# A change to a kernel

A Trainium2 kernel in raw Bass for eight cores. Each change is traced through the code before it is run; then its result is given, and at the end why.

## The inputs

From the reference program:

~~~python
D_MODEL = 2048
BATCH = 4
SEQ = 2048
DEPTH = 1
DEC_BATCH = 128
DEC_SEQ = 1
PAST_LEN = 16384
GLA_HEADS = 4
GLA_DK = 128
GLA_DV = 256
GLA_QK = GLA_HEADS * GLA_DK
GLA_V = GLA_HEADS * GLA_DV
GLA_GATE_RANK = 16
GLA_GATE_NORM = 16.0
RET_HEADS = 4
RET_DK = 256
RET_DV = 256
RET_QK = RET_HEADS * RET_DK
RET_V = RET_HEADS * RET_DV
ROPE_BASE = 10000.0
CHUNK = 64
EPS = 1e-6
D_FF = -(-8 * D_MODEL // (3 * 256)) * 256
SPLITS = (GLA_QK, GLA_QK, GLA_V, GLA_GATE_RANK, GLA_V, RET_QK, RET_QK, RET_V, RET_V, 2 * D_MODEL)
IN_WIDTH = sum(SPLITS)
def setup_inputs(seed: int = 0) -> dict:
    key = jax.random.key(seed)
    ks = jax.random.split(key, 20)
    nrm = lambda k, shape, s: jax.random.normal(k, shape, jnp.float32) * s
    gain = lambda k, shape: 1.0 + 0.01 * jax.random.normal(k, shape, jnp.float32)
    return {
        "x_prompt": nrm(ks[0], (BATCH, SEQ, D_MODEL), 1.0),
        "x_sample": nrm(ks[1], (DEC_BATCH, DEC_SEQ, D_MODEL), 1.0),
        "state_gla": nrm(ks[2], (DEPTH, DEC_BATCH, GLA_HEADS, GLA_DK, GLA_DV), 0.5),
        "state_ret": nrm(ks[3], (DEPTH, DEC_BATCH, RET_HEADS, RET_DK, RET_DV), 0.5),
        "norm_mix": gain(ks[4], (DEPTH, D_MODEL)),
        "w_in": nrm(ks[5], (DEPTH, D_MODEL, IN_WIDTH), D_MODEL ** -0.5),
        "w_gla_gate_up": nrm(ks[6], (DEPTH, GLA_GATE_RANK, GLA_QK), GLA_GATE_RANK ** -0.5),
        "b_gla_gate": nrm(ks[7], (DEPTH, GLA_QK), 0.1),
        "gla_norm_w": gain(ks[8], (DEPTH, GLA_DV)),
        "w_gla_up": nrm(ks[9], (DEPTH, GLA_V, D_MODEL), GLA_V ** -0.5),
        "ret_norm_w": gain(ks[10], (DEPTH, RET_DV)),
        "w_ret_up": nrm(ks[11], (DEPTH, RET_V, D_MODEL), RET_V ** -0.5),
        "w_out": nrm(ks[12], (DEPTH, D_MODEL, D_MODEL), D_MODEL ** -0.5),
        "norm_ffn": gain(ks[13], (DEPTH, D_MODEL)),
        "w_ffn_gate": nrm(ks[14], (DEPTH, D_MODEL, D_FF), D_MODEL ** -0.5),
        "w_ffn_up": nrm(ks[15], (DEPTH, D_MODEL, D_FF), D_MODEL ** -0.5),
        "w_ffn_down": nrm(ks[16], (DEPTH, D_FF, D_MODEL), D_FF ** -0.5),
        "norm_final": gain(ks[17], (D_MODEL,)),
    }
~~~

## The kernel

This version passes the check below. Parts that the changes do not touch are left out, as marked.

~~~python
import contextlib
import math
import numpy as np
import concourse.bass as bass
import concourse.mybir as mybir
from concourse.bass_utils import run_bass_kernel_spmd
F32 = mybir.dt.float32
BF16 = mybir.dt.bfloat16
AF = mybir.ActivationFunctionType
ALU = mybir.AluOpType
D = 2048
KT = 16
NS = 16
T_OWN = 1040
T_PRE = 1024
DFF = 5632
QA, KA, VA, GD, GA, QB, KB, VB, GB, MG = 0, 512, 1024, 2048, 2064, 3088, 4112, 5136, 6160, 7184
# ... lines 18 to 29 stand in the diff
        self.eng = eng
        self.seen = {}
    def wait_ge(self, sem, value):
        if value > self.seen.get(sem.name, 0):
            self.seen[sem.name] = value
            self.eng.wait_ge(sem, value)
class Count:
    def __init__(self, sem):
        self.sem = sem
        self.n = 0
    def mark(self, ins):
        ins.then_inc(self.sem, 1)
        self.n += 1
        return self.n
class GroupTable:
    def __init__(self):
        self.no, self.bank, self.use = {}, {}, {}
        self.used = [0] * 8
        self.rot = 0
    def add(self, key, banks):
        b = banks[self.rot % len(banks)]
        self.rot += 1
        self.no[key], self.bank[key], self.use[key] = len(self.no), b, self.used[b]
        self.used[b] += 1
class SlabTable:
    def __init__(self):
        self.slot, self.due, self.before, self.last = {}, {}, {}, {}
        self.order = []
        self.count = [0] * 4
        self.holder = [None] * 4
    def add(self, key, pieces):
# ... lines 61 to 65 left out
def unit_order(k):
# ... lines 67 to 83 left out
    done = 0
    for i, item in enumerate(dense):
# ... lines 86 to 88 left out
        done = upto
    if k % 8 == 7:
        out += steps_of(k)
    return out
def steps_of(k):
    p = UNITS[k][0]
    att = [("att", k, c, s) for c in range(8) for s in ((0, 1, 2) if p else (1, 2))]
    smp = [("smp", k, j) for j in range(NS + 4)] if p else []
    out = []
# ... lines 98 to 103 stand in the diff
    three, eight = (0, 1, 2), tuple(range(8))
    def slab(key, pieces):
        st.add(key, pieces)
        return key
    def group(key, banks, *slabs):
        gt.add(key, banks)
        for s in slabs:
            st.last[s] = gt.no[key]
# ... lines 112 to 146 left out
    for nt in range(16):
        slab(("MA", nt), 2)
        slab(("MU", nt), 2)
        for b in range(3):
            for q in ("ga", "gb"):
                group(("M", nt, b, q), eight, ("MA", nt))
            for q in ("ua", "ub"):
# ... lines 154 to 169 stand in the diff
            slab(("FU", f, j), 1)
            for q in range(2 if j < 5 else 1):
                for b in range(3):
                    group(("FG", f, j, q, b), eight, ("FG", f, j))
# ... lines 174 to 190 stand in the diff
    def din(n, s):
# ... lines 192 to 205 stand in the diff
    A = es.enter_context(nc.sbuf_tensor("arena", [128, NA], F32))
    AB = A.bitcast(BF16)
    ps = [es.enter_context(nc.psum_tensor("ps%d" % i, [128, 512], F32)) for i in range(8)]
    def Fv(off, n):
        return A[:, off // 4: off // 4 + n]
    def Hv(off, n):
        return AB[:, off // 2: off // 2 + n]
# ... lines 213 to 215 left out
    O_SML = 39424
    O_ONES = 40448
    O_GDT = 40960
    O_HT = 43072
    R0 = 76352
    W = R0 + 12288
# ... lines 222 to 230 left out
    O_OSTS = W + 73728
    O_ATM = [W + 73984 + i * 256 for i in range(2)]
    O_KTK = [W + 74496 + i * 512 for i in range(2)]
    O_U = [W + 75520 + i * 2048 for i in range(2)]
    O_ON = [W + 79616, W + 80128, W + 88320]
    O_OSB = [W + 80640, W + 81664, W + 88832]
    O_JNK2 = W + 82688
# ... lines 238 to 247 stand in the diff
    CMASK = CST[:, C_CM:C_CM + 128]
    IDB = Hv(O_IDB, 128)
    WGU = Hv(O_WGU, 512)
    SML = Fv(O_SML, 256)
    NEGB = SML[:, 0:4]; EPSC = SML[:, 4:5]; LNQ = SML[:, 5:6]
    SC = [SML[:, 16 + i * 8: 24 + i * 8] for i in range(10)]
    ELAST = [SML[:, 96 + 8 * i: 104 + 8 * i] for i in range(3)]
    EGS = [SML[:, 128 + 16 * i: 144 + 16 * i] for i in range(3)]
    ONES = Fv(O_ONES, 128)
    GDT = Hv(O_GDT, T_OWN)
    HT = Hv(O_HT, 16 * T_OWN).rearrange("p (k t) -> p k t", k=16)
    OT = Hv(O_OT, 16 * T_OWN).rearrange("p (k t) -> p k t", k=16)
    MT = Hv(O_MT, 16 * T_OWN).rearrange("p (k t) -> p k t", k=16)
# ... lines 261 to 267 stand in the diff
    S2 = [Fv(o, 9 * 256).rearrange("p (c e) -> p c e", c=9) for o in O_S2]
    SCR = [Fv(o, T_OWN) for o in O_SCR]
    SBF = Hv(O_SBF, 512)
    S0 = [Fv(o, 256) for o in O_S0]
    SN = [Fv(o, 256) for o in O_SN]
    SNB = [Hv(o, 256) for o in O_SNB]
    VM = [Hv(o, 256) for o in O_VM]
    KST = Hv(O_KST, 256)
    OSTS = Fv(O_OSTS, 32)
    ATM = [Hv(o, 128) for o in O_ATM]
    KTK = [Hv(o, 256) for o in O_KTK]
    U = [Fv(o, 512) for o in O_U]
    ON = [Hv(o, 256) for o in O_ON]
# ... lines 281 to 291 stand in the diff
    n_rot, n_e, n_o = len(rot_no), len(e_no), len(o_no)
    S = {}
    def sem(name):
# ... lines 295 to 303 stand in the diff
    state_out = sem("state_out"); y_out = sem("y_out")
    gemm_done = sem("gemm_done")
    emptied = [sem("emptied%d" % i) for i in range(8)]
    consts_ready = sem("consts_ready")
    x_rstd = sem("x_rstd"); xn_ready = sem("xn_ready")
    scores_done = sem("scores_done"); mask_done = sem("mask_done"); o_done = sem("o_done")
    ktr_done = sem("ktr_done"); ktk_ready = sem("ktk_ready"); kv_done = sem("kv_done")
    u_ready = sem("u_ready"); state_ready = sem("state_ready"); sbf_ready = sem("sbf_ready")
    osb_ready = sem("osb_ready"); mean_ready = sem("mean_ready"); ssq_ready = sem("ssq_ready")
    rstd_ready = sem("rstd_ready"); on_ready = sem("on_ready"); ont_done = sem("ont_done"); ot_ready = sem("ot_ready")
    rot_ready = sem("rot_ready"); cs_used = sem("cs_used")
    cumsum_ready = sem("cumsum_ready"); e_log = sem("e_log"); e_ready = sem("e_ready")
# ... lines 316 to 322 stand in the diff
    def own_no(k, c):
        return 8 * (k - 8) + c
    def smp_no(k, t, dt):
        p, br, h = UNITS[k]
        q = k - 8
        return (16 * 2 * q if q <= 4 else 128 + 16 * (q - 4)) + (2 * t + dt if br else t)
    def sbf_no(k, c):
# ... lines 330 to 345 left out
    def _(pe):
        w = Waits(pe)
        def begin(key):
            w.wait_ge(emptied[gt.bank[key]], gt.use[key])
            return ps[gt.bank[key]]
# ... lines 351 to 353 left out
        def emptied_of(key):
            w.wait_ge(emptied[gt.bank[key]], gt.use[key] + 1)
        def transposes(p, t, i):
            t0, t1 = TILES[min(p, 1)][t]
            n = t1 - t0
            xn = (XN if p < 2 else XN2)[i % 2]
            w.wait_ge(xn_ready, i + 1)
            for g in range(4):
                o = begin(("N", p, t, g))
                for j in range(4):
                    kt = g * 4 + j
                    ins = pe.matmul(o[:, j * 128: j * 128 + n], lhsT=xn[0:n, kt * 128:(kt + 1) * 128], rhs=IDB[0:n, 0:n], start=True, stop=True)
                ins.then_inc(gemm_done, 1)
        def att(k, c, s):
# ... lines 368 to 380 left out
            if s == 0:
                w.wait_ge(mask_done, a)
                w.wait_ge(ktk_ready, n)
                for dt in range(nd):
                    ins = pe.matmul(ps[3][:, 0:128], lhsT=KTt[hb][:, dt, c0:c1], rhs=QT[hb][:, dt, c0:c1], start=dt == 0, stop=dt == nd - 1)
                ins.then_inc(scores_done, 1)
            elif s == 1:
                if p:
# ... lines 389 to 393 left out
                    for dt in range(nd):
                        ins = pe.matmul(ps[4][:, 0:256], lhsT=QT[hb][:, dt, c0:c1], rhs=SBF[:, dt * 256:(dt + 1) * 256], start=False, stop=dt == nd - 1)
# ... lines 396 to 398 left out
                for dt in range(nd):
                    ins = pe.matmul(ps[3][:, 128 + dt * 128: 256 + dt * 128], lhsT=KTt[hb][:, dt, c0:c1], rhs=IDB, start=True, stop=True)
# ... lines 401 to 434 left out
        def smp(k, j):
# ... lines 436 to 439 left out
            if j == 0:
                w.wait_ge(sn_ready, smp_no(k, 0, 0))
                for dt in range(nd):
                    ins = pe.matmul(ps[7][0:16, dt * 128:(dt + 1) * 128], lhsT=KTt[hb][:, dt, 1024:1040], rhs=IDB, start=True, stop=True)
                ins.then_inc(kst_done, 1)
            elif j <= NS:
# ... lines 446 to 451 left out
                for dt in range(nd):
                    ins = pe.matmul(ps[7][:, dt * 256:(dt + 1) * 256], lhsT=KST[0:16, dt * 128:(dt + 1) * 128], rhs=VM[t % 2][0:16, :], start=True, stop=True)
# ... lines 454 to 456 left out
            elif j == NS + 2:
                w.wait_ge(osts_ready, q + 1)
                b4_free(o_no[(k, "s")], w)
                for ec in range(2):
                    ins = pe.matmul(ps[4][0:16, ec * 128:(ec + 1) * 128], lhsT=OSTS[:, ec * 16:(ec + 1) * 16], rhs=IDF, start=True, stop=True)
# ... lines 462 to 464 left out
        def fm(key, wv, c0, m, t0, t1):
            o = begin(key)[0:m, 0:t1 - t0]
            for kt in range(KT):
                ins = pe.matmul(o, lhsT=wv[:, kt, c0:c0 + m], rhs=HT[:, kt, t0:t1], start=kt == 0, stop=kt == KT - 1)
# ... lines 469 to 471 left out
        for p in (0, 1):
# ... lines 473 to 481 left out
            for k in range(8 * p, 8 * p + 8):
                br, h = UNITS[k][1:]
                for it in unit_order(k):
                    if it[0] == "rot":
                        t0, t1 = BLOCKS[p][it[2]]
                        wv = slab((it[1], k), 4096).rearrange("p (k n) -> p k n", k=KT)
                        for dt in (0, 1):
                            fm(("rot", k, it[1], it[2], dt), wv, dt * 128, 128, t0, t1)
                    elif it[0] == "gla":
                        t0, t1 = BLOCKS[p][it[2]]
                        wv = slab(("QK", k), 4096).rearrange("p (k n) -> p k n", k=KT)
                        fm(("gla", k, it[1], it[2]), wv, 0 if it[1] == "Q" else 128, 128, t0, t1)
                    elif it[0] == "E":
                        w.wait_ge(wgu_in, 16)
                        for b, (t0, t1) in enumerate(BLOCKS[p]):
                            emptied_of(("GD", p, b))
                            o = begin(("E", p, it[1], b))[:, 0:t1 - t0]
                            pe.matmul(o, lhsT=WGU[0:16, it[1] * 128:(it[1] + 1) * 128], rhs=GDT[0:16, t0:t1], start=True, stop=True).then_inc(gemm_done, 1)
                    elif it[0] in ("V", "S"):
                        t0, t1 = TILES[p][it[1]]
                        wv = slab((it[0], k), 4096).rearrange("p (k n) -> p k n", k=KT)
                        o = begin((it[0], k, it[1]))[0:t1 - t0, 0:256]
                        for kt in range(KT):
                            ins = pe.matmul(o, lhsT=HT[:, kt, t0:t1], rhs=wv[:, kt, :], start=kt == 0, stop=kt == KT - 1)
                        ins.then_inc(gemm_done, 1)
                    elif it[0] == "att":
                        att(it[1], it[2], it[3])
                    else:
                        smp(it[1], it[2])
        w.wait_ge(ot_ready, n_o)
        w.wait_ge(osb_ready, len(ret_no)); w.wait_ge(on_ready, n_o); w.wait_ge(u_ready, 128); w.wait_ge(sn_ready, smp_no(15, 15, 0) + 1); w.wait_ge(ktk_ready, 128); w.wait_ge(mask_done, 64)
# ... lines 513 to 519 stand in the diff
                    o = begin(("M", nt, b, q))[:, 0:t1 - t0]
# ... lines 521 to 567 stand in the diff
        own = Count(act_own)
        def gemm(key):
            w.wait_ge(gemm_done, gt.no[key] + 1)
            return ps[gt.bank[key]]
        def norm(i, xin, n, xn):
            sc = SC[i % 4]
            v = own.mark(act.activation(out=xn[0:n, :], in_=xin[0:n, :], func=AF.Square, accum_out=sc[0:n, 2:3]))
            w.wait_ge(act_own, v)
# ... lines 576 to 587 stand in the diff
            w.wait_ge(o_done, o + 1)
            o_ps = ps[4][0:n, 0:256]
            w.wait_ge(ssq_ready, o)
            if br == 0:
                act.activation(out=JNK2[0:n, :], in_=o_ps, func=AF.Square, accum_out=sc[0:n, 2:3]).then_inc(ssq_ready, 1)
            else:
                w.wait_ge(on_ready, o - 2)
                act.activation(out=OSB[o % 3][0:n, :], in_=o_ps, func=AF.Identity, accum_out=sc[0:n, 2:3]).then_inc(osb_ready, 1)
                w.wait_ge(mean_ready, ret_no[o] + 1)
                act.activation(out=JNK2[0:n, :], in_=OSB[o % 3][0:n, :], func=AF.Square, bias=sc[0:n, 3:4], accum_out=sc[0:n, 2:3]).then_inc(ssq_ready, 1)
            w.wait_ge(ssq_ready, o + 1)
            v = own.mark(act.activation(out=sc[0:n, 0:1], in_=sc[0:n, 2:3], func=AF.Ln, scale=1.0 / 256, bias=EPSC[0:n, :]))
            w.wait_ge(act_own, v)
            act.activation(out=sc[0:n, 1:2], in_=sc[0:n, 0:1], func=AF.Exp, scale=-0.5).then_inc(rstd_ready, 1)
# ... lines 602 to 627 left out
        def smp(k, j):
# ... lines 629 to 634 left out
            elif j <= NS:
                t = j - 1
                for dt in range(nd):
# ... lines 638 to 642 left out
                    dst = rs[t, h, dt * 128:(dt + 1) * 128, :] if br else gs[t, h]
# ... lines 644 to 653 left out
        for p in (0, 1):
# ... lines 655 to 667 left out
            for k in range(8 * p, 8 * p + 8):
                br, h = UNITS[k][1:]
                for it in unit_order(k):
# ... lines 671 to 694 left out
                    elif it[0] == "V":
                        t0, t1 = TILES[p][it[1]]
                        key = ("V", k, it[1])
                        act.activation(out=VS[k % 2][0:t1 - t0, it[1], :], in_=gemm(key)[0:t1 - t0, 0:256], func=AF.Copy).then_inc(emptied[gt.bank[key]], 1)
                    elif it[0] == "S":
# ... lines 700 to 704 left out
                        if i2 >= 2:
                            pk = ("S", 8 + (i2 - 2) // 9, (i2 - 2) % 9)
                            w.wait_ge(emptied[gt.bank[pk]], gt.use[pk] + 1)
                        v = own.mark(act.activation(out=th, in_=o, func=AF.Exp, scale=-1.0))
                        w.wait_ge(act_own, v)
                        v = own.mark(act.activation(out=th, in_=th, func=AF.Ln, bias=1.0))
                        w.wait_ge(act_own, v)
                        act.activation(out=th, in_=th, func=AF.Exp, scale=-1.0).then_inc(silu_sig, 1)
                    elif it[0] == "att":
                        att(it[1], it[2], it[3])
# ... lines 715 to 773 stand in the diff
        own = Count(dve_own)
        def gemm(key):
            w.wait_ge(gemm_done, gt.no[key] + 1)
            return ps[gt.bank[key]]
        def scale_rows(out, in0, scalar):
            return dve.tensor_scalar(out=out, in0=in0, scalar1=scalar, scalar2=0.0, op0=ALU.mult, op1=ALU.add)
        def norm(i, p, t, xin, xn, nwc):
            t0, t1 = TILES[min(p, 1)][t]
            n = t1 - t0
            w.wait_ge(x_rstd, i + 1)
            scale_rows(xn[0:n, :], xin[0:n, :], SC[i % 4][0:n, 1:2]).then_inc(xn_ready, 1)
            for g in range(4):
                key = ("N", p, t, g)
                o = gemm(key)
                dve.tensor_tensor(out=HT[:, g * 4:(g + 1) * 4, t0:t1], in0=o[:, :].rearrange("p (a b) -> p a b", a=4)[:, :, 0:n],
                                  in1=CST[:, nwc + g * 4: nwc + (g + 1) * 4].unsqueeze(2).broadcast_to([128, 4, n]), op=ALU.mult).then_inc(emptied[gt.bank[key]], 1)
        def rot(k, q, b):
# ... lines 791 to 794 left out
            col = C_DQ if q == "Q" else C_DK
            dst = (QT if q == "Q" else KTt)[k % 2]
# ... lines 797 to 839 left out
        def post(o, k, n, t0, t1):
            p, br, h = UNITS[k]
            nwc = C_RENW if br else C_GANW
# ... lines 843 to 908 left out
        for p in (0, 1):
# ... lines 910 to 912 left out
            for k in range(8 * p, 8 * p + 8):
                br, h = UNITS[k][1:]
                for it in unit_order(k):
                    if it[0] == "rot":
                        rot(k, it[1], it[2])
                    elif it[0] == "gla":
# ... lines 919 to 922 left out
                        dst, tab = (QT, SCR[2]) if it[1] == "Q" else (KTt, SCR[3])
                        dve.tensor_tensor(out=dst[k % 2][:, 0, t0:t1], in0=gemm(key)[:, 0:t1 - t0], in1=tab[:, t0:t1], op=ALU.mult).then_inc(emptied[gt.bank[key]], 1)
                    elif it[0] == "E":
# ... lines 926 to 930 left out
                        for c in range(8):
                            ins = dve.tensor_tensor_scan(out=SCR[1][:, c * 128:(c + 1) * 128], data0=ONES[:, 0:128], data1=SCR[0][:, c * 128:(c + 1) * 128],
                                                         initial=0.0, op0=ALU.mult, op1=ALU.add)
                        ins.then_inc(cumsum_ready, 1)
                    elif it[0] == "S":
                        n = TILES[p][it[1]][1] - TILES[p][it[1]][0]
                        key = ("S", k, it[1])
                        i2 = 9 * (k - 8) + it[1]
                        w.wait_ge(silu_sig, i2 + 1)
                        dve.tensor_tensor(out=S2[k % 2][0:n, it[1], :], in0=gemm(key)[0:n, 0:256], in1=TH[i2 % 2][0:n, :], op=ALU.mult).then_inc(emptied[gt.bank[key]], 1)
                    elif it[0] == "att":
                        att(it[1], it[2], it[3])
                    elif it[0] == "smp":
# ... lines 944 to 1013 stand in the diff
        pool.dma_start(out=WGU[0:16, :], in_=w_gup).then_inc(wgu_in, 16)
        def cols(src, c0, n, kt):
            return src[:, c0:c0 + n].rearrange("(k p) n -> p k n", p=128)
        for key in st.order:
            s = st.slot[key]
            if st.before[key] is not None:
                w.wait_ge(gemm_done, st.last[st.before[key]] + 1)
            name = key[0]
            if name in ("GD", "Q", "K", "V", "S"):
# ... lines 1023 to 1027 left out
                pool.dma_start(out=v, in_=cols(w_in, base, n, KT)).then_inc(ring_in[s], 16)
            elif name == "QK":
                h = UNITS[key[1]][2]
                v = RING[s].rearrange("p (k n) -> p k n", k=KT)
                pool.dma_start(out=v[:, :, 0:128], in_=cols(w_in, QA + h * 128, 128, KT)).then_inc(ring_in[s], 16)
                pool.dma_start(out=v[:, :, 128:256], in_=cols(w_in, KA + h * 128, 128, KT)).then_inc(ring_in[s], 16)
# ... lines 1034 to 1052 left out
    def _(sp):
        w = Waits(sp)
        sp.dma_start(out=CST, in_=cst).then_inc(const_in, 16)
        i = 0
        for p in (0, 1):
            src = xo if p else xp
# ... lines 1059 to 1062 left out
            for k in range(8 * p, 8 * p + 8):
                for it in unit_order(k):
                    if it[0] == "rot":
# ... lines 1066 to 1068 left out
                        if p and r == rot_no[(8, "Q", 0)]:
                            w.wait_ge(emptied[gt.bank[("gla", 7, "K", 1)]], gt.use[("gla", 7, "K", 1)] + 1)
# ... lines 1071 to 1073 left out
                    elif it[0] == "smp" and 1 <= it[2] <= NS:
                        br, h = UNITS[it[1]][1:]
                        t = it[2] - 1
                        for dt in range(2 if br else 1):
# ... lines 1078 to 1080 left out
                            sp.dma_start(out=S0[j % 4], in_=src_).then_inc(s0_in[j % 4], 16)
                    elif it[0] == "att" and p and it[2] == 7 and it[3] == 2:
                        br, h = UNITS[it[1]][1:]
                        w.wait_ge(state_ready, chunk_no(it[1], 7) + 1)
                        if br == 0:
                            sp.dma_start(out=gp[h], in_=state(br, h)).then_inc(state_out, 16)
                        else:
                            sp.dma_start(out=rp[h].rearrange("(d p) e -> p d e", p=128), in_=state(br, h).rearrange("p (d e) -> p d e", d=2)).then_inc(state_out, 16)
        n_smp = smp_no(15, 15, 0) + 1
# ... lines 1090 to 1105 stand in the diff
def _consts():
    ident = np.eye(128, dtype=np.float32)
    jj = np.arange(128)
    cmask = (jj[:, None] <= jj[None, :]).astype(np.float32)
    dq = np.zeros((128, 4, 128), np.float32)
    dk = np.zeros((128, 4, 128), np.float32)
    for h in range(4):
        dq[:, h, :] = np.exp((jj + 1) * _LG[h])[None, :]
        dk[:, h, :] = (np.exp(-(jj + 1) * _LG[h]) / 16.0)[None, :]
    return ident, cmask, dq.reshape(128, 512), dk.reshape(128, 512)
def _rope(pos):
    half = 128
    inv = (np.float32(10000.0) ** (-(np.arange(half, dtype=np.float32) / np.float32(half)))).astype(np.float32)
    ang = pos.astype(np.float32)[None, :] * inv[:, None]
    return np.stack([np.cos(ang), np.sin(ang)], axis=1).astype(np.float32)
def kernel(x_prompt, x_sample, state_gla, state_ret, norm_mix, w_in, w_gla_gate_up, b_gla_gate,
# ... lines 1122 to 1129 left out
    col = lambda v: np.ascontiguousarray(f(v).reshape(-1, 128).T)
    cst = np.zeros((128, NCST), np.float32)
    cst[:, C_ID:C_ID + 128] = ident
    cst[:, C_CM:C_CM + 128] = cmask
    cst[:, C_DQ:C_DQ + 512] = dq
    cst[:, C_DK:C_DK + 512] = dk
    cst[:, C_NMIX:C_NMIX + 16] = col(norm_mix[0])
    cst[:, C_NFFN:C_NFFN + 16] = col(norm_ffn[0])
# ... lines 1138 to 1148 stand in the diff
    for c in range(8):
        b, half = c // 2, c % 2
        xo = np.concatenate([x_prompt[b, half * 1024:(half + 1) * 1024], x_sample[c * NS:(c + 1) * NS, 0]], axis=0)
# ... lines 1152 to 1158 stand in the diff
        in_maps.append(m)
    res = run_bass_kernel_spmd(nc, in_maps, core_ids=list(range(8)))
    R = res.results
    y_prompt = np.zeros((4, 2048, D), np.float32)
    y_sample = np.zeros((128, 1, D), np.float32)
    gla_p = np.zeros((1, 4, 4, 128, 256), np.float32)
    ret_p = np.zeros((1, 4, 4, 256, 256), np.float32)
    gla_s = np.zeros((1, 128, 4, 128, 256), np.float32)
# ... lines 1167 to 1174 stand in the diff
        gla_s[0, c * NS:(c + 1) * NS] = R[c]["gs"]
        ret_s[0, c * NS:(c + 1) * NS] = R[c]["rs"]
    return (y_prompt, y_sample, gla_p, ret_p, gla_s, ret_s)
~~~

## The check

Each version is built for the chip and then run in the instruction-level simulator with its race detector on. The run must end, and the outputs must be finite and agree with the reference within bounds. A version can fail by a data race, a semaphore race, a deadlock, NaN or inf, wrong values, a read of memory that it has not written, or a refusal by the build. The simulator fills memory that was never written with NaN and refuses most reads of bytes that still belong to an earlier tile.

## Change 1, to the kernel above

~~~diff
--- before.py
+++ after.py
@@ -18,12 +18,13 @@
 IN_W = 11280
 EPS = 1e-6
 NCST = 1344
-C_ID, C_CM, C_DQ, C_DK, C_NMIX, C_NFFN, C_BG, C_GANW, C_RENW = 0, 128, 256, 768, 1280, 1296, 1312, 1316, 1318
+C_ID, C_CM, C_DQ, C_DK, C_NMIX, C_NFFN, C_BG, C_GANW, C_RENW, C_NFIN = 0, 128, 256, 768, 1280, 1296, 1312, 1316, 1318, 1320
 _LG = np.log1p(-np.exp(np.linspace(math.log(1.0 / 32), math.log(1.0 / 512), 4))).astype(np.float32).astype(np.float64)
 GAMMA = [float(np.exp(_LG[h])) for h in range(4)]
 G128 = [float(np.exp(128.0 * _LG[h])) for h in range(4)]
 BLOCKS = ([(0, 512), (512, 1024)], [(0, 512), (512, 1024), (1024, 1040)])
 TILES = ([(i * 128, (i + 1) * 128) for i in range(8)], [(i * 128, (i + 1) * 128) for i in range(8)] + [(1024, 1040)])
+FB = [(0, 348), (348, 694), (694, 1040)]
 UNITS = [(p, br, h) for p in (0, 1) for br in (1, 0) for h in range(4)]
 class Waits:
     def __init__(self, eng):
@@ -98,6 +99,8 @@
     for i in range(max(len(att), len(smp))):
         out += att[i:i + 1] + smp[i:i + 1]
     return out
+def column_order():
+    return [(nt, b) for nt in range(12) for b in range(3)] + [(nt, b) for b in range(3) for nt in range(12, 16)]
 def tables():
     gt, st = GroupTable(), SlabTable()
     rot_no, e_no, o_no, s_no = {}, {}, {}, {}
@@ -154,16 +157,11 @@
                 group(("M", nt, b, q), eight, ("MU", nt))
     for cg in range(8):
         slab(("O", cg), 1)
-    for cg in range(4):
-        for t in range(9):
-            group(("O", cg, t), eight, ("O", cg))
-    for t in range(10):
-        if t < 9:
-            for cg in range(4, 8):
-                group(("O", cg, t), eight, ("O", cg))
-        if t >= 1:
-            for g in range(4):
-                group(("N", 2, t - 1, g), eight)
+    for nt, b in column_order():
+        group(("O", nt, b), eight, ("O", nt // 2))
+        if nt == 13 and b:
+            group(("R2", b - 1), eight)
+    group(("R2", 2), eight)
     for f in range(4):
         for j in range(6):
             slab(("FG", f, j), 1)
@@ -174,17 +172,11 @@
                     group(("FU", f, j, q, b), eight, ("FU", f, j))
         for cg in range(8):
             slab(("FD", f, cg), 1)
-        if f < 3:
-            for cg in range(8):
-                for t in range(9):
-                    group(("FD", f, cg, t), eight, ("FD", f, cg))
-        else:
-            for cg in range(4):
-                for t in range(9):
-                    group(("FD", f, cg, t), eight, ("FD", f, cg))
-            for t in range(9):
-                for cg in range(4, 8):
-                    group(("FD", f, cg, t), eight, ("FD", f, cg))
+        for nt, b in (column_order() if f == 3 else [(nt, b) for nt in range(16) for b in range(3)]):
+            group(("FD", f, nt, b), eight, ("FD", f, nt // 2))
+            if f == 3 and nt == 13 and b:
+                group(("RF", b - 1), eight)
+    group(("RF", 2), eight)
     return gt, st, rot_no, e_no, o_no
 def build_program():
     nc = bass.Bass("TRN2", target_bir_lowering=False)
@@ -192,14 +184,14 @@
         return nc.dram_tensor(n, s, F32, kind="ExternalInput").ap()
     def dout(n, s):
         return nc.dram_tensor(n, s, F32, kind="ExternalOutput").ap()
-    xo = din("xo", [T_OWN, D]); xp = din("xp", [T_PRE, D])
+    xo = din("xo", [T_OWN, D]); xoT = din("xoT", [D, T_OWN]); xp = din("xp", [T_PRE, D])
     sg = din("sg", [NS, 4, 128, 256]); sr = din("sr", [NS, 4, 256, 256])
     w_in = din("w_in", [D, IN_W]); w_gup = din("w_gup", [16, 512])
     w_aup = din("w_aup", [1024, D]); w_bup = din("w_bup", [1024, D]); w_out = din("w_out", [D, D])
     w_fg = din("w_fg", [D, DFF]); w_fu = din("w_fu", [D, DFF]); w_fd = din("w_fd", [DFF, D])
-    cst = din("cst", [128, NCST]); nfb = din("nfb", [128, D])
+    cst = din("cst", [128, NCST])
     cso = din("cso", [128, 2, T_OWN]); csp = din("csp", [128, 2, T_PRE])
-    yo = dout("yo", [T_OWN, D]); gp = dout("gp", [4, 128, 256]); rp = dout("rp", [4, 256, 256])
+    yoT = dout("yoT", [D, T_OWN]); gp = dout("gp", [4, 128, 256]); rp = dout("rp", [4, 256, 256])
     gs = dout("gs", [NS, 4, 128, 256]); rs = dout("rs", [NS, 4, 256, 256])
     es = contextlib.ExitStack()
     NA = 53008
@@ -238,10 +230,10 @@
     O_TH = [W + 83712 + i * 1024 for i in range(2)]
     O_OT = W + 89856
     O_MT = W
-    O_MG = W + 33280
+    O_MG = R0
     O_X1 = W + 33280
-    O_LATE = W + 107008
-    assert O_OT + 33280 <= NA * 4 and O_LATE + 12288 <= NA * 4
+    O_LATE = O_X1 + 66560
+    assert O_OT + 33280 <= NA * 4 and O_LATE + 18432 <= NA * 4
     RING = [Hv(i * 8192, 4096) for i in range(4)]
     CST = Fv(O_CST, NCST)
     IDF = CST[:, C_ID:C_ID + 128]
@@ -261,7 +253,6 @@
     SST = Fv(R0, 12 * 256)
     XT = [Fv(O_OT + 8192 * i, D) for i in range(3)]
     XN = [Hv(O_OT + 24576 + 4096 * i, D) for i in range(2)]
-    XN2 = [Hv(O_LATE + 8192 + 4096 * i, D) for i in range(2)]
     QT = [Hv(o, 2 * T_OWN).rearrange("p (d t) -> p d t", d=2) for o in O_QT]
     KTt = [Hv(o, 2 * T_OWN).rearrange("p (d t) -> p d t", d=2) for o in O_KT]
     VS = [Hv(o, 9 * 256).rearrange("p (c e) -> p c e", c=9) for o in O_VS]
@@ -281,11 +272,12 @@
     OSB = [Fv(o, 256) for o in O_OSB]
     JNK2 = Hv(O_JNK2, 256)
     TH = [Fv(o, 256) for o in O_TH]
-    MGT = [Fv(O_MG + i * 2048, 512) for i in range(5)]
-    X1 = [Fv(O_X1 + i * 8192, D) for i in range(9)]
-    FT = [Fv(O_LATE + i * 2048, 512) for i in range(4)]
-    NFB = Fv(O_LATE, D)
-    JN = Hv(O_LATE + 8192, D)
+    MGT = [Fv(O_MG + i * 1408, 348) for i in range(8)]
+    X1T = Fv(O_X1, 16 * T_OWN).rearrange("p (k t) -> p k t", k=16)
+    FT = [Fv(O_LATE + i * 1408, 348) for i in range(2)]
+    SQ = [Fv(O_LATE + 2816 + i * 1408, 348) for i in range(2)]
+    ACC = [Fv(O_LATE + 5632 + i * 1408, 348) for i in range(3)]
+    RST = [Fv(O_LATE + 9856 + i * 1408, 348) for i in range(3)]
     def state(br, h):
         return SST[:, h * 256:(h + 1) * 256] if br == 0 else SST[:, 1024 + h * 512: 1536 + h * 512]
     gt, st, rot_no, e_no, o_no = tables()
@@ -295,9 +287,9 @@
         S[name] = es.enter_context(nc.semaphore(name))
         return S[name]
     ring_in = [sem("ring_in%d" % i) for i in range(4)]
-    const_in = sem("const_in"); wgu_in = sem("wgu_in"); nfb_in = sem("nfb_in")
+    const_in = sem("const_in"); wgu_in = sem("wgu_in")
     x_in = [sem("x_in%d" % i) for i in range(3)]
-    x1_in = [sem("x1_in%d" % i) for i in range(9)]
+    x1_in = [sem("x1_in%d" % i) for i in range(4)]
     cs_in = sem("cs_in")
     s0_in = [sem("s0_in%d" % i) for i in range(4)]
     sn_out = [sem("sn_out%d" % i) for i in range(4)]
@@ -316,7 +308,8 @@
     silu_sig = sem("silu_sig")
     kst_done = sem("kst_done"); kst_ready = sem("kst_ready"); vm_ready = sem("vm_ready"); outer_done = sem("outer_done")
     sn_ready = sem("sn_ready"); snb_ready = sem("snb_ready"); os_done = sem("os_done"); osts_ready = sem("osts_ready")
-    sig_ready = sem("sig_ready"); mt_ready = sem("mt_ready"); y_ready = sem("y_ready")
+    mt_ready = sem("mt_ready"); y_ready = sem("y_ready")
+    sq_ready = sem("sq_ready"); acc_ready = sem("acc_ready"); col_rstd = sem("col_rstd"); h2_ready = sem("h2_ready")
     act_own = sem("act_own"); dve_own = sem("dve_own")
     def chunk_no(k, c):
         return 8 * k + c
@@ -513,7 +506,7 @@
         for nt in range(16):
             ma = slab(("MA", nt), 4096).rearrange("p (k n) -> p k n", k=KT)
             mu = slab(("MU", nt), 2048).rearrange("p (k n) -> p k n", k=8)
-            for b, (t0, t1) in enumerate(BLOCKS[1]):
+            for b, (t0, t1) in enumerate(FB):
                 fm(("M", nt, b, "ga"), ma, 0, 128, t0, t1)
                 fm(("M", nt, b, "gb"), ma, 128, 128, t0, t1)
                 for q, c0, r0 in (("ua", 0, 0), ("ub", 128, 8)):
@@ -521,47 +514,42 @@
                     for kt in range(8):
                         ins = pe.matmul(o, lhsT=mu[:, kt, c0:c0 + 128], rhs=OT[:, r0 + kt, t0:t1], start=kt == 0, stop=kt == 7)
                     ins.then_inc(gemm_done, 1)
-        def down(key, slab_key, nk, src, t):
-            t0, t1 = TILES[1][t]
+        def columns(key, slab_key, nk, nt, b):
+            t0, t1 = FB[b]
             wv = slab(slab_key, nk * 256).rearrange("p (k n) -> p k n", k=nk)
-            o = begin(key)[0:t1 - t0, 0:256]
+            o = begin(key)[:, 0:t1 - t0]
             for kt in range(nk):
-                ins = pe.matmul(o, lhsT=src[:, kt, t0:t1], rhs=wv[:, kt, :], start=kt == 0, stop=kt == nk - 1)
+                ins = pe.matmul(o, lhsT=wv[:, kt, (nt % 2) * 128:(nt % 2) * 128 + 128], rhs=MT[:, kt, t0:t1], start=kt == 0, stop=kt == nk - 1)
             ins.then_inc(gemm_done, 1)
+        def column_sums(key, b, n_acc):
+            w.wait_ge(acc_ready, n_acc)
+            n = FB[b][1] - FB[b][0]
+            pe.matmul(begin(key)[:, 0:n], lhsT=ONES, rhs=ACC[b][:, 0:n], start=True, stop=True).then_inc(gemm_done, 1)
         w.wait_ge(mt_ready, 48)
-        for cg in range(4):
-            for t in range(9):
-                down(("O", cg, t), ("O", cg), KT, MT, t)
-        for t in range(10):
-            if t < 9:
-                for cg in range(4, 8):
-                    down(("O", cg, t), ("O", cg), KT, MT, t)
-            if t >= 1:
-                transposes(2, t - 1, 17 + t - 1)
-        for t in range(9):
-            for g in range(4):
-                emptied_of(("N", 2, t, g))
+        acc_at = {}
+        for x, (nt, b) in enumerate(column_order()):
+            acc_at[b] = x + 1
+        for nt, b in column_order():
+            columns(("O", nt, b), ("O", nt // 2), KT, nt, b)
+            if nt == 13 and b:
+                column_sums(("R2", b - 1), b - 1, acc_at[b - 1])
+        column_sums(("R2", 2), 2, acc_at[2])
         for f in range(4):
             for j in range(6):
                 ncols = 256 if j < 5 else 128
                 wg = slab(("FG", f, j), KT * ncols).rearrange("p (k n) -> p k n", k=KT)
                 wu = slab(("FU", f, j), KT * ncols).rearrange("p (k n) -> p k n", k=KT)
                 for q in range(ncols // 128):
-                    for b, (t0, t1) in enumerate(BLOCKS[1]):
+                    for b, (t0, t1) in enumerate(FB):
+                        w.wait_ge(h2_ready, 16 * (b + 1))
                         fm(("FG", f, j, q, b), wg, q * 128, 128, t0, t1)
                         fm(("FU", f, j, q, b), wu, q * 128, 128, t0, t1)
             emptied_of(("FU", f, 5, 0, 2))
-            if f < 3:
-                for cg in range(8):
-                    for t in range(9):
-                        down(("FD", f, cg, t), ("FD", f, cg), 11, MT, t)
-            else:
-                for cg in range(4):
-                    for t in range(9):
-                        down(("FD", f, cg, t), ("FD", f, cg), 11, MT, t)
-                for t in range(9):
-                    for cg in range(4, 8):
-                        down(("FD", f, cg, t), ("FD", f, cg), 11, MT, t)
+            for nt, b in (column_order() if f == 3 else [(nt, b) for nt in range(16) for b in range(3)]):
+                columns(("FD", f, nt, b), ("FD", f, nt // 2), 11, nt, b)
+                if f == 3 and nt == 13 and b:
+                    column_sums(("RF", b - 1), b - 1, 48 + acc_at[b - 1])
+        column_sums(("RF", 2), 2, 48 + acc_at[2])
     @block.scalar
     def _(act):
         w = Waits(act)
@@ -576,12 +564,6 @@
             v = own.mark(act.activation(out=sc[0:n, 0:1], in_=sc[0:n, 2:3], func=AF.Ln, scale=1.0 / D, bias=EPSC[0:n, :]))
             w.wait_ge(act_own, v)
             act.activation(out=sc[0:n, 1:2], in_=sc[0:n, 0:1], func=AF.Exp, scale=-0.5).then_inc(x_rstd, 1)
-        def sigmoid(dst, src, bank, done):
-            act.activation(out=dst, in_=src, func=AF.Exp, scale=-1.0).then_inc(emptied[bank], 1)
-            w.wait_ge(emptied[bank], done)
-            v = own.mark(act.activation(out=dst, in_=dst, func=AF.Ln, bias=1.0))
-            w.wait_ge(act_own, v)
-            return act.activation(out=dst, in_=dst, func=AF.Exp, scale=-1.0)
         def head_norm(o, k, n):
             br = UNITS[k][1]
             sc = SC[4 + o % 6]
@@ -715,59 +697,55 @@
                     elif it[0] == "smp":
                         smp(it[1], it[2])
         z = 0
+        w.wait_ge(state_out, 16 * 8)
         for nt in range(16):
-            for b, (t0, t1) in enumerate(BLOCKS[1]):
+            for b, (t0, t1) in enumerate(FB):
                 n = t1 - t0
                 for x, q, u in ((0, "ga", "ua"), (1, "gb", "ub")):
                     key = ("M", nt, b, q)
                     o = gemm(key)[:, 0:n]
-                    if z:
-                        pk = ("M", nt, b - 1, u) if b else ("M", nt - 1, 2, u)
+                    if z >= 2:
+                        pk = ("M", (z - 2) // 3, (z - 2) % 3, u)
                         w.wait_ge(emptied[gt.bank[pk]], gt.use[pk] + 1)
-                    sigmoid(MGT[x][:, 0:n], o, gt.bank[key], gt.use[key] + 1).then_inc(sig_ready, 1)
+                    act.activation(out=MGT[4 * (z % 2) + x][:, 0:n], in_=o, func=AF.Sigmoid).then_inc(emptied[gt.bank[key]], 1)
                 z += 1
-        for t in range(9):
-            n = TILES[1][t][1] - TILES[1][t][0]
-            key = ("O", 7, t)
+        sq = [0]
+        def squares(key, nt, b):
+            t0, t1 = FB[b]
             w.wait_ge(emptied[gt.bank[key]], gt.use[key] + 1)
-            if t >= 2:
-                w.wait_ge(gemm_done, gt.no[("N", 2, t - 2, 3)] + 1)
-            if i >= 4:
-                w.wait_ge(xn_ready, i - 3)
-            norm(i, X1[t], n, XN2[i % 2])
-            i += 1
-        r = 0
+            out = ACC[b] if nt == 0 else SQ[sq[0] % 2]
+            w.wait_ge(acc_ready, sq[0] - 1)
+            act.activation(out=out[:, 0:t1 - t0], in_=X1T[:, nt, t0:t1], func=AF.Square).then_inc(sq_ready, 1)
+            sq[0] += 1
+        def rstd(key, b):
+            n = FB[b][1] - FB[b][0]
+            o = gemm(key)[:, 0:n]
+            act.activation(out=RST[b][:, 0:n], in_=o, func=AF.Ln, scale=1.0 / D, bias=EPSC).then_inc(emptied[gt.bank[key]], 1)
+            w.wait_ge(emptied[gt.bank[key]], gt.use[key] + 1)
+            act.activation(out=RST[b][:, 0:n], in_=RST[b][:, 0:n], func=AF.Exp, scale=-0.5).then_inc(col_rstd, 1)
+        for nt, b in column_order():
+            squares(("O", nt, b), nt, b)
+            if nt == 13 and b:
+                rstd(("R2", b - 1), b - 1)
+        rstd(("R2", 2), 2)
         past = []
         for f in range(4):
             for j in range(6):
                 for q in range(2 if j < 5 else 1):
-                    for b, (t0, t1) in enumerate(BLOCKS[1]):
-                        key = ("FG", f, j, q, b)
+                    for b, (t0, t1) in enumerate(FB):
+                        key, ku = ("FG", f, j, q, b), ("FU", f, j, q, b)
                         o = gemm(key)[:, 0:t1 - t0]
-                        if r == 0:
-                            w.wait_ge(emptied[gt.bank[("N", 2, 8, 3)]], gt.use[("N", 2, 8, 3)] + 1)
+                        r = len(past)
                         if r >= 2:
                             w.wait_ge(emptied[gt.bank[past[r - 2]]], gt.use[past[r - 2]] + 1)
-                        past.append(key)
-                        ft = FT[r % 2][:, 0:t1 - t0]
-                        v = own.mark(act.activation(out=ft, in_=o, func=AF.Exp, scale=-1.0))
-                        w.wait_ge(act_own, v)
-                        v = own.mark(act.activation(out=ft, in_=ft, func=AF.Ln, bias=1.0))
-                        w.wait_ge(act_own, v)
-                        act.activation(out=ft, in_=ft, func=AF.Exp, scale=-1.0).then_inc(sig_ready, 1)
-                        r += 1
-        for t in range(9):
-            n = TILES[1][t][1] - TILES[1][t][0]
-            key = ("FD", 3, 7, t)
-            w.wait_ge(emptied[gt.bank[key]], gt.use[key] + 1)
-            if t:
-                w.wait_ge(x_rstd, i)
-            else:
-                w.wait_ge(nfb_in, 16)
-            if i >= 4:
-                w.wait_ge(y_ready, t - 3)
-            norm(i, X1[t], n, JN)
-            i += 1
+                        past.append(ku)
+                        act.activation(out=FT[r % 2][:, 0:t1 - t0], in_=o, func=AF.Silu).then_inc(emptied[gt.bank[key]], 1)
+        for nt, b in column_order():
+            squares(("FD", 3, nt, b), nt, b)
+            if nt == 13 and b:
+                w.wait_ge(h2_ready, 48)
+                rstd(("RF", b - 1), b - 1)
+        rstd(("RF", 2), 2)
     @block.vector
     def _(dve):
         w = Waits(dve)
@@ -944,70 +922,74 @@
                         smp(it[1], it[2])
         z = 0
         for nt in range(16):
-            for b, (t0, t1) in enumerate(BLOCKS[1]):
+            for b, (t0, t1) in enumerate(FB):
                 n = t1 - t0
-                for x, u in ((0, "ua"), (1, "ub")):
-                    key = ("M", nt, b, u)
-                    w.wait_ge(sig_ready, 2 * z + x + 1)
-                    w.wait_ge(mt_ready, z)
-                    dve.tensor_tensor(out=MGT[2 + x][:, 0:n], in0=gemm(key)[:, 0:n], in1=MGT[x][:, 0:n], op=ALU.mult).then_inc(emptied[gt.bank[key]], 1)
+                m = MGT[4 * (z % 2): 4 * (z % 2) + 4]
+                for x, q, u in ((0, "ga", "ua"), (1, "gb", "ub")):
+                    key, kg = ("M", nt, b, u), ("M", nt, b, q)
+                    w.wait_ge(emptied[gt.bank[kg]], gt.use[kg] + 1)
+                    w.wait_ge(mt_ready, z - 1)
+                    dve.tensor_tensor(out=m[2 + x][:, 0:n], in0=gemm(key)[:, 0:n], in1=m[x][:, 0:n], op=ALU.mult).then_inc(emptied[gt.bank[key]], 1)
                     w.wait_ge(emptied[gt.bank[key]], gt.use[key] + 1)
-                dve.tensor_tensor(out=MT[:, nt, t0:t1], in0=MGT[2][:, 0:n], in1=MGT[3][:, 0:n], op=ALU.add).then_inc(mt_ready, 1)
+                dve.tensor_tensor(out=MT[:, nt, t0:t1], in0=m[2][:, 0:n], in1=m[3][:, 0:n], op=ALU.add).then_inc(mt_ready, 1)
                 z += 1
-        def down(key, cg, t):
-            n = TILES[1][t][1] - TILES[1][t][0]
-            xs = X1[t][0:n, cg * 256:(cg + 1) * 256]
-            dve.tensor_tensor(out=xs, in0=xs, in1=gemm(key)[0:n, 0:256], op=ALU.add).then_inc(emptied[gt.bank[key]], 1)
-        for cg in range(4):
-            for t in range(9):
-                w.wait_ge(x1_in[t], 16)
-                down(("O", cg, t), cg, t)
-        for t in range(10):
-            if t < 9:
-                for cg in range(4, 8):
-                    down(("O", cg, t), cg, t)
-            if t >= 1:
-                norm(i, 2, t - 1, X1[t - 1], XN2[i % 2], C_NFFN)
-                i += 1
+        def add_columns(key, nt, b):
+            t0, t1 = FB[b]
+            xs = X1T[:, nt, t0:t1]
+            dve.tensor_tensor(out=xs, in0=xs, in1=gemm(key)[:, 0:t1 - t0], op=ALU.add).then_inc(emptied[gt.bank[key]], 1)
+        sq = [0]
+        def add_squares(nt, b):
+            n = FB[b][1] - FB[b][0]
+            w.wait_ge(sq_ready, sq[0] + 1)
+            w.wait_ge(acc_ready, sq[0])
+            if nt == 0:
+                dve.tensor_copy(out=SML[:, 180:181], in_=EPSC).then_inc(acc_ready, 1)
+            else:
+                dve.tensor_tensor(out=ACC[b][:, 0:n], in0=ACC[b][:, 0:n], in1=SQ[sq[0] % 2][:, 0:n], op=ALU.add).then_inc(acc_ready, 1)
+            sq[0] += 1
+        def norm_columns(b, nwc, out, count, done):
+            t0, t1 = FB[b]
+            w.wait_ge(col_rstd, count)
+            for kt in range(16):
+                dve.scalar_tensor_tensor(out=out[:, kt, t0:t1], in0=X1T[:, kt, t0:t1], scalar=CST[:, nwc + kt:nwc + kt + 1], in1=RST[b][:, 0:t1 - t0],
+                                         op0=ALU.mult, op1=ALU.mult).then_inc(done, 1)
+        order = column_order()
+        for x, (nt, b) in enumerate(order):
+            if b == 0 or x >= 36:
+                w.wait_ge(x1_in[nt // 4], 16)
+            add_columns(("O", nt, b), nt, b)
+            if x:
+                add_squares(*order[x - 1])
+            if nt == 14 and b:
+                norm_columns(b - 1, C_NFFN, HT, b, h2_ready)
+        add_squares(*order[47])
+        norm_columns(2, C_NFFN, HT, 3, h2_ready)
         r = 0
-        last = None
         for f in range(4):
             for j in range(6):
                 for q in range(2 if j < 5 else 1):
-                    for b, (t0, t1) in enumerate(BLOCKS[1]):
+                    for b, (t0, t1) in enumerate(FB):
                         n = t1 - t0
                         kg, ku = ("FG", f, j, q, b), ("FU", f, j, q, b)
-                        w.wait_ge(sig_ready, 96 + r + 1)
-                        if last is not None:
-                            w.wait_ge(emptied[gt.bank[last]], gt.use[last] + 1)
-                        dve.tensor_tensor(out=FT[2 + r % 2][:, 0:n], in0=gemm(kg)[:, 0:n], in1=FT[r % 2][:, 0:n], op=ALU.mult).then_inc(emptied[gt.bank[kg]], 1)
                         w.wait_ge(emptied[gt.bank[kg]], gt.use[kg] + 1)
-                        dve.tensor_tensor(out=MT[:, j * 2 + q, t0:t1], in0=FT[2 + r % 2][:, 0:n], in1=gemm(ku)[:, 0:n], op=ALU.mult).then_inc(emptied[gt.bank[ku]], 1)
-                        last = ku
+                        dve.tensor_tensor(out=MT[:, j * 2 + q, t0:t1], in0=FT[r % 2][:, 0:n], in1=gemm(ku)[:, 0:n], op=ALU.mult).then_inc(emptied[gt.bank[ku]], 1)
                         r += 1
             if f < 3:
-                for cg in range(8):
-                    for t in range(9):
-                        key = ("FD", f - 1, cg, t) if f else ("O", cg, t)
+                for nt in range(16):
+                    for b in range(3):
+                        key = ("FD", f - 1, nt, b) if f else ("O", nt, b)
                         w.wait_ge(emptied[gt.bank[key]], gt.use[key] + 1)
-                        down(("FD", f, cg, t), cg, t)
-        for cg in range(4):
-            for t in range(9):
-                key = ("FD", 2, cg, t)
-                w.wait_ge(emptied[gt.bank[key]], gt.use[key] + 1)
-                down(("FD", 3, cg, t), cg, t)
-        w.wait_ge(nfb_in, 16)
-        for t in range(10):
-            if t < 9:
-                for cg in range(4, 8):
-                    key = ("FD", 2, cg, t)
-                    w.wait_ge(emptied[gt.bank[key]], gt.use[key] + 1)
-                    down(("FD", 3, cg, t), cg, t)
-            if t >= 1:
-                n = TILES[1][t - 1][1] - TILES[1][t - 1][0]
-                w.wait_ge(x_rstd, i + 1)
-                dve.scalar_tensor_tensor(out=X1[t - 1][0:n, :], in0=X1[t - 1][0:n, :], scalar=SC[i % 4][0:n, 1:2], in1=NFB[0:n, :], op0=ALU.mult, op1=ALU.mult).then_inc(y_ready, 1)
-                i += 1
+                        add_columns(("FD", f, nt, b), nt, b)
+        for x, (nt, b) in enumerate(order):
+            key = ("FD", 2, nt, b)
+            w.wait_ge(emptied[gt.bank[key]], gt.use[key] + 1)
+            add_columns(("FD", 3, nt, b), nt, b)
+            if x:
+                add_squares(*order[x - 1])
+            if nt == 14 and b:
+                norm_columns(b - 1, C_NFIN, X1T, 3 + b, y_ready)
+        add_squares(*order[47])
+        norm_columns(2, C_NFIN, X1T, 6, y_ready)
     @block.gpsimd
     def _(pool):
         w = Waits(pool)
@@ -1090,16 +1072,19 @@
         for j in range(4):
             w.wait_ge(sn_out[j], 16 * (n_smp // 4))
         w.wait_ge(state_out, 16 * 8)
-        w.wait_ge(mt_ready, 48)
-        for t, (t0, t1) in enumerate(TILES[1]):
-            sp.dma_start(out=X1[t][0:t1 - t0, :], in_=xo[t0:t1, :]).then_inc(x1_in[t], 16)
-        key = ("FU", 3, 5, 0, 2)
-        w.wait_ge(emptied[gt.bank[key]], gt.use[key] + 1)
-        sp.dma_start(out=NFB, in_=nfb).then_inc(nfb_in, 16)
-        for t, (t0, t1) in enumerate(TILES[1]):
-            w.wait_ge(y_ready, t + 1)
-            sp.dma_start(out=yo[t0:t1, :], in_=X1[t][0:t1 - t0, :]).then_inc(y_out, 16)
-        w.wait_ge(y_out, 16 * 9)
+        w.wait_ge(ot_ready, n_o)
+        w.wait_ge(sbf_ready, 72)
+        xv = xoT.rearrange("(k p) t -> p k t", p=128)
+        for g in range(4):
+            if g == 3:
+                w.wait_ge(gemm_done, gt.no[("M", 15, 2, "ub")] + 1)
+            sp.dma_start(out=X1T[:, 4 * g:4 * g + 4, :], in_=xv[:, 4 * g:4 * g + 4, :]).then_inc(x1_in[g], 16)
+        yv = yoT.rearrange("(k p) t -> p k t", p=128)
+        for b, (t0, t1) in enumerate(FB):
+            for g in range(4):
+                w.wait_ge(y_ready, 16 * b + 4 * g + 4)
+                sp.dma_start(out=yv[:, 4 * g:4 * g + 4, t0:t1], in_=X1T[:, 4 * g:4 * g + 4, t0:t1]).then_inc(y_out, 16)
+        w.wait_ge(y_out, 16 * 12)
     es.close()
     return nc
 _CACHE = {}
@@ -1138,11 +1123,11 @@
     cst[:, C_BG:C_BG + 4] = col(b_gla_gate[0])
     cst[:, C_GANW:C_GANW + 2] = col(gla_norm_w[0])
     cst[:, C_RENW:C_RENW + 2] = col(ret_norm_w[0])
-    nfb = np.ascontiguousarray(np.broadcast_to(f(norm_final)[None, :], (128, D)))
+    cst[:, C_NFIN:C_NFIN + 16] = col(norm_final)
     shared = {
         "w_in": f(w_in[0]), "w_gup": f(w_gla_gate_up[0]), "w_aup": f(w_gla_up[0]), "w_bup": f(w_ret_up[0]),
         "w_out": f(w_out[0]), "w_fg": f(w_ffn_gate[0]), "w_fu": f(w_ffn_up[0]), "w_fd": f(w_ffn_down[0]),
-        "cst": cst, "nfb": nfb,
+        "cst": cst,
     }
     in_maps = []
     zeros_pre = np.zeros((T_PRE, D), np.float32)
@@ -1152,7 +1137,7 @@
         xp = x_prompt[b, 0:1024] if half == 1 else zeros_pre
         pos_o = np.concatenate([np.arange(half * 1024, (half + 1) * 1024), np.full(NS, 16384)])
         m = dict(shared)
-        m.update({"xo": np.ascontiguousarray(xo), "xp": np.ascontiguousarray(xp),
+        m.update({"xo": np.ascontiguousarray(xo), "xoT": np.ascontiguousarray(xo.T), "xp": np.ascontiguousarray(xp),
                   "sg": np.ascontiguousarray(state_gla[0, c * NS:(c + 1) * NS]),
                   "sr": np.ascontiguousarray(state_ret[0, c * NS:(c + 1) * NS]),
                   "cso": _rope(pos_o), "csp": _rope(np.arange(0, 1024))})
@@ -1167,8 +1152,8 @@
     ret_s = np.zeros((1, 128, 4, 256, 256), np.float32)
     for c in range(8):
         b, half = c // 2, c % 2
-        y_prompt[b, half * 1024:(half + 1) * 1024] = R[c]["yo"][0:1024]
-        y_sample[c * NS:(c + 1) * NS, 0] = R[c]["yo"][1024:1040]
+        y_prompt[b, half * 1024:(half + 1) * 1024] = R[c]["yoT"].T[0:1024]
+        y_sample[c * NS:(c + 1) * NS, 0] = R[c]["yoT"].T[1024:1040]
         if half == 1:
             gla_p[0, b] = R[c]["gp"]
             ret_p[0, b] = R[c]["rp"]
~~~

### Trace

1. The diff, in order.
 - Constants: `C_NFIN` = 1320, `FB` (348, 346 and 346 columns), `column_order()`.
 - `tables()`: "O" and "FD" groups keyed `(nt, b)`; new groups "R2" and "RF"; "N" groups with p=2 dropped.
 - DRAM: `xoT` and `yoT` in; `yo` and `nfb` out.
 - Layout: `O_MG = R0`; `O_LATE = O_X1 + 66560`; new `MGT`, `X1T`, `FT`, `SQ`, `ACC`, `RST`; `XN2`, `NFB`, `JN` removed.
 - Semaphores: `sq_ready`, `acc_ready`, `col_rstd`, `h2_ready` added; `sig_ready`, `nfb_in` removed; `x1_in` cut to 4.
 - PE: `FB` in M/FG/FU; `columns`, `column_sums`.
 - Scalar: `AF.Sigmoid`, `AF.Silu`, `squares`, `rstd`.
 - Vector: `add_columns`, `add_squares`, `norm_columns`.
 - SP: earlier residual loads, 12 stores; the `mt_ready` wait goes.
 - Host: transposed input and output.

2. Layout. W = 76352 + 12288 = 88640. `X1T` is 16·1040·4 = 66560 bytes, from W+33280 to W+99840. `O_LATE` = W+99840 = 188480; plus 18432 gives 206912, and NA·4 = 212032. The last late buffer, `RST[2]`, ends at 9856 + 3·1408 = 14080. `MGT` takes 8·1408 = 11264 of the 12288 bytes at R0. `C_NFIN` ends at 1336, under 1344. Everything fits.

3. Does `X1T` trample live `OT`? `OT` starts at W+89856, which is `X1T` offset 56576; at 4160 bytes per row this is inside kt 13. Groups g=0..2 (kt 0..11) end at W+83200, below it. Group 3 waits for `gt.no[("M", 15, 2, "ub")] + 1`, the last reader of `OT`. The late buffers also lie on `OT`, but their first write (`squares`) needs `emptied` of an O group, so PE has already finished M; the Trainium skill's TensorE page states that matmuls complete in program order. No overlap of live bytes there.

4. Groups 0..2 now load before M is done. Who still uses W+33280..W+83200? `U`, `ON[0:2]`, `OSB[0:2]` and `JNK2` (ending exactly at W+83200) lie there, with the attention buffers. SP waits for `sn_out`, `state_out` 128, `ot_ready` n_o and `sbf_ready` 72. `ot_ready` at n_o follows every output's scores, mask, norm and transpose; `state_out` follows the last state update, hence the last `kv` and `U`; `sn_out` covers the sample states. The last `SBF` write has no later reader, and `sbf_ready` 72 covers it. Is 72 reachable? Nine casts for each of eight own units gives 72, but the increments and `sbf_no` are in left-out lines. The printed lines show no user outside these waits.

5. `MGT` on `SST`. Scalar first waits `state_out` 16·8, so all eight state stores have been read out. Vector writes `m[2]` only after `emptied` of the gate bank, which that scalar write increments. For z=0,1 there is no prior use; at z=2 scalar waits `("M", 0, 0, u)`, the reader of the same half; at z=47 it waits z=45, (15,0). Vector's `w.wait_ge(mt_ready, z - 1)` means add z-2 is done before `m[2+x]` is rewritten. Two halves, both guarded.

6. Group numbering. `column_order()` gives 36 pairs with nt<12, then b=0: nt 12..15 (x=36..39), b=1: 40..43, b=2: 44..47. Tables place R2/0 after (13,1), x=41, R2/1 after x=45, R2/2 at the end; PE issues the same. `acc_at` = {0:40, 1:44, 2:48}. So `gemm_done` counts match `gt.no`, and each new bank has one increment: O by vector, R2/RF by scalar.

7. Can R2/0 stall? PE at x=41 waits `acc_ready` 40, produced by `add_squares(order[39])` at vector's x=40, which needs only O(12,1) and square 39. Scalar squares x=41, then waits for R2/0. Vector at x=42 adds (14,1), adds square 41, then waits `col_rstd` 1. PE goes on past R2/0 without needing that norm until R2/1 waits `acc_ready` 44. The last sum waits 48, which vector's trailing `add_squares(order[47])` supplies. For f=3 the counters continue, 48+40 and so on. No cycle.

8. `SQ` and `ACC`. Square x waits `acc_ready` x-1, meaning add x-2 has released `SQ[x%2]`. For nt=0 scalar writes `ACC[b]` directly, and vector counts with a one-column copy into `SML[:, 180:181]`; `EGS` ends at 176, and successive copies are ordered by the wait on `acc_ready`. In the second pass `ACC` was last read by R2 matmuls, for which scalar waited in `gemm`.

9. `RST` and `HT`. `rstd` waits for its Ln before its Exp. Its second use follows `h2_ready` 48, so the first norm is finished reading. `HT` is rewritten after all M matmuls; PE waits `h2_ready` 16, 32, 48 for b=0,1,2. Vector's final in-place norm of `X1T` follows `col_rstd`, which follows every square of that block.

10. `X1T` adds: x1 waits cover each nt at b=0, and every x≥36. FD 0 waits `emptied` of O, FD f of FD f-1. FD 0's gemm also follows PE's wait on `h2_ready` 48, so the norm's reads precede the overwrite. `FT[r%2]` waits for FU r-2; vector takes it after the FG bank's `emptied`, which carries the Silu write. `MT` rewrites need the FU gemm, issued after the previous down pass. PE then waits for the last FU.

11. Operands. `columns` takes 128 weight columns of the 256-wide slab, (nt%2)·128, with `MT` as moving; output 348 fp32 is below 512. `ONES` as fp32 weights sums partitions and broadcasts; its filling is in left-out lines, but vector's scans read it long before and PE depends on them. `scalar_tensor_tensor` has both tensors in SBUF at partition 0. `XN2` remains in `transposes`, evaluated only for p≥2, which is never called. Sigmoid and Silu are in the ScalarE function list of the Trainium skill; the gate is then silu(g)·u, equal to the old three-step product. Table loads cost time only.

12. Slabs 6 and 7 are both resident while nt 12..15 alternate; four slots exist, and `st.last` takes the final group of each. Stores wait `y_ready` 16b+4g+4, with last value 48; `y_out` waits 12·16. The host reads `yoT.T`. All indices agree.

13. Nothing traced fails. The riskiest new access is the early `X1T` load over the attention buffers, closed by `w.wait_ge(ot_ready, n_o)` with `w.wait_ge(sbf_ready, 72)`. The remaining doubt is the left-out users of that range and the 72 count. The forecast is a pass.

Verdict before the run: it passes the check (chance of passing: 71 in 100).

### Result

The version passed the check. It also gave the right result on a Trainium2 chip.

## Why change 1 passed

A near version failed with a data race:

~~~text
RaceCondition: Single-core race (core 0)
WRITE(arena) without proper synchronization with prior op READ(arena) that updates state_out to 128, but this WRITE only waited on state_out >= 112. The prior op is SDMA packets on HWDGE queue of SP (qSPDynamicHW) engines 0,1,2,3,4,5,6,7,8,9,10,11,12,13,14,15 (#249 on engine 0).
Prior Instruction I-28223 :  SP DMACopy out=[dt.float32@gp_set+98304:[[256, 128], [1, 256]]] in=[dt.float32@arena_set+19856:[[53008, 128], [1, 256]]] queue=qSPDynamicHW mode=Copy oob_is_err=True cce_op=AluOpType.bypass single_packet=False ant_dge_precooked=True  update:S[state_out]+=16
[cut]
~~~

From that version to this one:

~~~diff
--- before.py
+++ after.py
@@ -698,4 +698,5 @@
                         smp(it[1], it[2])
         z = 0
+        w.wait_ge(state_out, 16 * 8)
         for nt in range(16):
             for b, (t0, t1) in enumerate(FB):
~~~

The riskiest spot is `O_MG = R0`, which puts the gate buffers on `SST = Fv(R0, 12 * 256)`, whose states SP is still storing. Scalar's `w.wait_ge(state_out, 16 * 8)`, ahead of the M loop, keeps it right. The near version lacks only that line.

Its message fits. Arena element 19856 is byte 79424, which is R0 + 3072, and `gp_set+98304` is 3·128·256. So the reader is the store of `state(0, 3)`, bytes 3072 to 4096 of `SST`. `MGT[2]` starts at 2·1408 = 2816 and its 348 floats (1392 bytes) end at 4208, while `MGT[0]` and `MGT[1]` end by 2800 and `MGT[3]` starts at 4224. The unnamed WRITE is therefore likely vector's `m[2]` product at z = 0. The eighth store raises `state_out` to 128, but the write was ordered only after 112. Where that weaker wait comes from is not printed.

In the passing version vector inherits the full wait: scalar writes the gate after 128 and increments the gate bank's `emptied`, and vector waits on it. The deciding rule is in the message: a write must be ordered after a DMA's read of the same bytes. SP's own wait for 128 does not order vector's `m[2]` product at z = 0. Before the change `MGT` sat at W + 33280, off `SST`. The near version on a chip: not run.

The trace in hindsight. The forecast was right. Step 5 decided it: it placed `MGT` on `SST`, cited scalar's wait for 16·8, and carried that order to vector through the gate bank's `emptied`; the near version's race is what that wait prevents. Step 2 takes the end of a 1408-byte slot for the end of a buffer, and `RST[2]`, 348 floats or 1392 bytes, ends at 14064, not 14080. Step 4 rested on left-out lines for the 72 count and for the users under the early load, and step 11 for the filling of `ONES`. The pass settles these for the simulator, and the chip's right result agrees with it. Step 13 named the early `X1T` load as riskiest; the near version's race shows that the `MGT` overlay was exposed too.

To carry over. When a change moves scratch buffers onto memory that output DMAs still read, compute which store each new buffer overlaps and check that the first writer, or an engine it waits on, waits for the last store's count; another queue's wait does not order it.
